# A change to a kernel

A Trainium2 kernel in raw Bass for eight cores. Each change is traced through the code before it is run; then its result is given, and at the end why.

## The reference

~~~python
import math
import jax, jax.numpy as jnp
from jax import lax
import numpy as np
D_MODEL = 1024
BATCH = 8
SEQ = 2048
DEPTH = 2
CHUNK = 64
N_MIXERS = 2
N_A = (DEPTH + 1) // 2
N_B = DEPTH // 2
GMLP_BLOCK = 128
D_GATE = 2 * D_MODEL
A_GROUPS = 8
A_GROUP_DIM = D_GATE // A_GROUPS
CONV_WIDTH = 3
D_FF = 4 * D_MODEL
LN_EPS = 1e-5
DEEPNORM_ALPHA = (2.0 * DEPTH) ** 0.25
DEEPNORM_BETA = (8.0 * DEPTH) ** -0.25
kernel_name = "hybrid_sgu_shortconv_deepnorm_trunk"
def layer_norm(x, g, b):
    xf = x.astype(jnp.float32)
    mu = jnp.mean(xf, axis=-1, keepdims=True)
    var = jnp.mean(jnp.square(xf - mu), axis=-1, keepdims=True)
    y = (xf - mu) * lax.rsqrt(var + LN_EPS) * g.astype(jnp.float32) + b.astype(jnp.float32)
    return y.astype(x.dtype)
def spatial_gating_mixer(x, w_in, b_in, v_g, v_b, w_s, b_s, w_out, b_out):
    bsz, seq, _ = x.shape
    h = jax.nn.gelu(x @ w_in + b_in, approximate=False)
    u, v = h[..., :D_GATE], h[..., D_GATE:]
    v = layer_norm(v, v_g, v_b)
    v = v.reshape(bsz, seq // GMLP_BLOCK, GMLP_BLOCK, A_GROUPS, A_GROUP_DIM)
    chunk_id = jnp.arange(GMLP_BLOCK) // CHUNK
    mask = chunk_id[:, None] >= chunk_id[None, :]
    w = jnp.where(mask[None], w_s, jnp.zeros_like(w_s))
    v = jnp.einsum('gts,bnsgc->bntgc', w, v) + b_s.T[None, None, :, :, None]
    y = u * v.reshape(bsz, seq, D_GATE)
    return y @ w_out + b_out
def short_conv_mixer(x, w_in, conv_w, w_out):
    bch = x @ w_in
    b_gate = bch[..., :D_MODEL]
    c_gate = bch[..., D_MODEL:2 * D_MODEL]
    h = bch[..., 2 * D_MODEL:]
    h = c_gate * h
    h = lax.conv_general_dilated(
        h, conv_w[:, None, :].astype(h.dtype),
        window_strides=(1,), padding=[(CONV_WIDTH - 1, 0)],
        dimension_numbers=('NWC', 'WIO', 'NWC'),
        feature_group_count=D_MODEL)
    return (b_gate * h) @ w_out
def squared_relu_mlp(x, w1, w2):
    return jnp.square(jax.nn.relu(x @ w1)) @ w2
def setup_inputs(seed: int = 0) -> dict:
    key = jax.random.key(seed)
    ks = jax.random.split(key, 20)
    f32 = jnp.float32
    nrm = lambda k, shape, scale: jax.random.normal(k, shape, f32) * scale
    x = jax.random.normal(ks[0], (BATCH, SEQ, D_MODEL), f32)
    ln_g = 1.0 + nrm(ks[1], (DEPTH, 2, D_MODEL), 0.02)
    ln_b = nrm(ks[2], (DEPTH, 2, D_MODEL), 0.02)
    a_w_in = nrm(ks[3], (N_A, D_MODEL, 2 * D_GATE), D_MODEL ** -0.5)
    a_b_in = nrm(ks[4], (N_A, 2 * D_GATE), 0.02)
    a_v_g = 1.0 + nrm(ks[5], (N_A, D_GATE), 0.02)
    a_v_b = nrm(ks[6], (N_A, D_GATE), 0.02)
    a_w_s = nrm(ks[7], (N_A, A_GROUPS, GMLP_BLOCK, GMLP_BLOCK), GMLP_BLOCK ** -0.5)
    a_b_s = 1.0 + nrm(ks[8], (N_A, A_GROUPS, GMLP_BLOCK), 0.02)
    a_w_out = nrm(ks[9], (N_A, D_GATE, D_MODEL), DEEPNORM_BETA * D_GATE ** -0.5)
    a_b_out = nrm(ks[10], (N_A, D_MODEL), 0.02)
    b_w_in = nrm(ks[11], (N_B, D_MODEL, 3 * D_MODEL), D_MODEL ** -0.5)
    b_conv = nrm(ks[12], (N_B, CONV_WIDTH, D_MODEL), CONV_WIDTH ** -0.5)
    b_w_out = nrm(ks[13], (N_B, D_MODEL, D_MODEL), DEEPNORM_BETA * D_MODEL ** -0.5)
    mlp_w1 = nrm(ks[14], (DEPTH, D_MODEL, D_FF), D_MODEL ** -0.5)
    mlp_w2 = nrm(ks[15], (DEPTH, D_FF, D_MODEL), DEEPNORM_BETA * D_FF ** -0.5)
    return {"x": x, "ln_g": ln_g, "ln_b": ln_b,
            "a_w_in": a_w_in, "a_b_in": a_b_in, "a_v_g": a_v_g, "a_v_b": a_v_b,
            "a_w_s": a_w_s, "a_b_s": a_b_s, "a_w_out": a_w_out, "a_b_out": a_b_out,
            "b_w_in": b_w_in, "b_conv": b_conv, "b_w_out": b_w_out,
            "mlp_w1": mlp_w1, "mlp_w2": mlp_w2}
def reference(x, ln_g, ln_b, a_w_in, a_b_in, a_v_g, a_v_b, a_w_s, a_b_s, a_w_out,
              a_b_out, b_w_in, b_conv, b_w_out, mlp_w1, mlp_w2):
    alpha = jnp.asarray(DEEPNORM_ALPHA, x.dtype)
    for i in range(DEPTH):
        j = i // N_MIXERS
        if i % N_MIXERS == 0:
            mix = spatial_gating_mixer(x, a_w_in[j], a_b_in[j], a_v_g[j], a_v_b[j],
                                       a_w_s[j], a_b_s[j], a_w_out[j], a_b_out[j])
        else:
            mix = short_conv_mixer(x, b_w_in[j], b_conv[j], b_w_out[j])
        x = layer_norm(alpha * x + mix, ln_g[i, 0], ln_b[i, 0])
        x = layer_norm(alpha * x + squared_relu_mlp(x, mlp_w1[i], mlp_w2[i]),
                       ln_g[i, 1], ln_b[i, 1])
    return x
~~~

## The kernel

This version passes the check below. Parts that the changes do not touch are left out, as marked.

~~~python
from contextlib import ExitStack
import numpy as np
import concourse.bass as bass
import concourse.mybir as mybir
from concourse.bass_utils import run_bass_kernel_spmd
F32 = mybir.dt.float32
BF16 = mybir.dt.bfloat16
AF = mybir.ActivationFunctionType
ALU = mybir.AluOpType
D = 1024
SEQ = 2048
NB = 8
TH = 1024
NT = TH // 128
ALPHA = float((2.0 * 2) ** 0.25)
EPS = 1e-5
ENGINES = ("pe", "act", "dve", "pool", "sp")
GEMM = 0.2165
# ... lines 19 to 34 left out
        self.fn, cost, _ = alts[eng]
        self.held = False
        self.is_dma = is_dma
        self.stream = stream
        self.cost = cost
        self.xfer = xfer
        self.table = table
# ... lines 42 to 47 left out
class Prog:
# ... lines 49 to 54 left out
        self.bank_busy = {}
    def add(self, eng, fn, reads=(), writes=(), is_dma=False, stream=None, cost=0.2, xfer=0.0, table=None, lock=None):
        if lock is None:
            lock = eng == "pool" and not is_dma
        return self.record({eng: (fn, cost, lock)}, reads, writes, is_dma, stream, xfer, table)
    def either(self, alts, reads=(), writes=()):
# ... lines 61 to 89 left out
        for s_, _ in op.deps:
# ... lines 91 to 99 left out
    def schedule(self):
# ... lines 101 to 129 left out
        table = None
        left = len(self.ops)
        self.order = []
        while left:
# ... lines 134 to 178 left out
            if e == "act" and op.table is not None and op.table != table:
                c += 1.3
                table = op.table
# ... lines 182 to 233 left out
    def finalize(self):
        self.schedule()
        known = {e: {} for e in ENGINES}
        for op in self.order:
# ... lines 238 to 249 left out
            for k, (v, src) in sorted(need.items(), key=lambda kv: -kv[1][1].fin):
# ... lines 251 to 256 left out
                if k[0] == "dma":
                    op.waits.append(("dma", src.stream, v))
                else:
                    src.signal = True
                    op.waits.append(("eng", src, None))
# ... lines 262 to 269 left out
    def emit_engine(self, name, eng, sem_eng, sem_dma):
        for op in self.eng_ops[name]:
# ... lines 272 to 276 left out
            ins = op.fn(eng)
            if op.is_dma:
                ins.then_inc(sem_dma[op.stream], 16)
            elif op.signal:
                ins.then_inc(sem_eng[name], 1)
# ... lines 282 to 288 left out
def prepare_weights(inp):
# ... lines 290 to 296 left out
    wsm = np.concatenate([_fblocks(a_w_in[:, :2048]), _fblocks(b_w_in[:, :1024]), _fblocks(w1[0]), _fblocks(w1[1])], axis=0)
# ... lines 298 to 301 left out
    for cb in range(2):
        big.append(_tblock(a_w_out, 0, 2048, cb * 512))
    for l in range(2):
        for fh in range(2):
            for cb in range(2):
                big.append(_tblock(w2[l], fh * 2048, 2048, cb * 512))
    big.append(np.concatenate([_tblock(b_w_out, 0, 1024, 0), _tblock(b_w_out, 0, 1024, 512)], axis=1))
    for i in (1, 2):
        big.append(np.concatenate([_tblock(b_w_in, 0, 1024, i * 1024), _tblock(b_w_in, 0, 1024, i * 1024 + 512)], axis=1))
    wbig = np.ascontiguousarray(np.stack(big, axis=0))
# ... lines 312 to 320 left out
    rows = np.zeros((12, 1024), np.float32)
    ln_g = f(inp["ln_g"]); ln_b = f(inp["ln_b"])
    for l in range(2):
        for s in range(2):
            rows[l * 2 + s] = ln_g[l, s]
            rows[4 + l * 2 + s] = ln_b[l, s]
    rows[8] = f(inp["a_b_out"])[0]
    rows[9:11] = b_in[2048:].reshape(2, 1024)
    rows[11] = f(inp["a_b_s"])[0].reshape(1024)
    wsT = np.ascontiguousarray(f(inp["a_w_s"])[0].transpose(2, 0, 1).reshape(128, 1024))
    return {"wsm": wsm, "wbig": wbig, "cols": cols, "rows": rows, "wsT": wsT}
# ... lines 332 to 347 stand in the diff
def B_(i):
    return [("B", i, 0), ("B", i, 1)]
def X_(tt):
    return [("xres", tt, 0), ("xres", tt, 1)]
def build_nc(layers=(0, 1)):
    nc = bass.Bass("TRN2", target_bir_lowering=False)
    x_d = nc.dram_tensor("x", [SEQ, D], F32, kind="ExternalInput")
    wsm_d = nc.dram_tensor("wsm", [88, 128, 1024], F32, kind="ExternalInput")
    wbig_d = nc.dram_tensor("wbig", [15, 128, 8192], F32, kind="ExternalInput")
    cols_d = nc.dram_tensor("cols", [128, NCOLS], F32, kind="ExternalInput")
    rows_d = nc.dram_tensor("rows", [12, 1024], F32, kind="ExternalInput")
    wsT_d = nc.dram_tensor("wsT", [128, 1024], F32, kind="ExternalInput")
    out_d = nc.dram_tensor("out", [SEQ, D], F32, kind="ExternalOutput")
    x_ap = x_d.ap()
    out_ap = out_d.ap()
    wsm_ap = wsm_d.ap()
    wbig_ap = wbig_d.ap()
    def row_bc(r0, n, parts=128):
        return bass.AP(rows_d, r0, [[0, parts], [1, n]])
    es = ExitStack()
    with es:
        def sb(name, shape, dt):
            return es.enter_context(nc.sbuf_tensor(name, shape, dt))
        xres = sb("xres", [128, NT, D], F32)
        xT = sb("xT", [128, 8, TH], BF16)
        H = sb("H", [128, 16, TH], BF16)
        wbig = [sb(f"wbig{i}", [128, 16, 512], BF16) for i in range(4)]
        wsm = [sb(f"wsm{i}", [128, 8, 128], BF16) for i in range(NSM)]
        scrA = sb("scrA", [128, 2052], F32)
        scrB = [sb(f"scrB{i}", [128, 1024], F32) for i in range(2)]
        t1 = [sb(f"t1_{i}", [128, 512], F32) for i in range(2)]
        xball = sb("xball", [128, 3 * D], BF16)
        xb = ([xball[:, i * D:(i + 1) * D] for i in range(3)]
              + [scrB[i].bitcast(BF16)[:, j * D:(j + 1) * D] for i in range(2) for j in range(2)])
        xb_keys = [("xb", i) for i in range(3)] + [("B", i, j) for i in range(2) for j in range(2)]
        lnc = sb("lnc", [128, 2, D], F32)
# ... lines 384 to 387 left out
        ident = sb("ident", [128, 128], BF16)
        cols = sb("cols_sb", [128, NCOLS], F32)
        convst = sb("convst", [128, 8, 2], F32)
        st = [sb(f"st{i}", [128, 4, 6], F32) for i in range(2)]
        mv = [sb(f"mv{i}", [128, 2], F32) for i in range(2)]
        rs = [sb(f"rs{i}", [128, 1], F32) for i in range(2)]
        nm = [sb(f"nm{i}", [128, 1], F32) for i in range(2)]
        mhalf = sb("mhalf", [128, 1], F32)
        sel = sb("sel", [128, 1], F32)
        psum = [es.enter_context(nc.psum_tensor(f"ps{i}", [128, 512], F32)) for i in range(8)]
        vn = ([xres[:, i, :].bitcast(BF16) for i in range(4)] + [s_.bitcast(BF16)[:] for s_ in scrB]
              + [xres[:, 4 + i, :].bitcast(BF16) for i in range(2)])
        vn_keys = [X_(i) for i in range(4)] + [B_(0), B_(1), X_(4), X_(5)]
        vraw = [scrA[:, 0:2048], xres[:, 6:8, :].rearrange("p a b -> p (a b)")]
        vraw_keys = [[A_(q * 512, (q + 1) * 512) for q in range(4)], [[("xres", 6 + q // 2, q % 2)] for q in range(4)]]
# ... lines 403 to 409 stand in the diff
            assert not P.bank_busy.get(b, False)
            return b
        def use_sm(blk):
            slot = state["sm"] % NSM
            state["sm"] += 1
            P.add("pool", lambda e: e.dma_start(out=wsm[slot][:].rearrange("p a b -> p (a b)"), in_=wsm_ap[blk]),
                  writes=[("ws", slot)], is_dma=True, stream=("ws", slot), cost=0.55, xfer=0.52)
            return slot
        def use_big(blk):
            slot = state["big"] % 4
            state["big"] += 1
            for q in range(4):
                P.add("pool", lambda e, q=q: e.dma_start(
                    out=wbig[slot][:, 4 * q:4 * q + 4, :].rearrange("p a b -> p (a b)"),
                    in_=wbig_ap[blk][:, q * 2048:(q + 1) * 2048]),
                    writes=[("wb", slot, q)], is_dma=True, stream=("wb", slot, q), cost=0.55, xfer=1.05)
            return slot
        def load_x(h, tt, queue="sp"):
            r0 = (h * NT + tt) * 128
            P.add(queue, lambda e: e.dma_start(out=xres[:, tt, :], in_=x_ap[r0:r0 + 128, :]),
                  writes=X_(tt), is_dma=True, stream=("xr", tt, queue), cost=0.7, xfer=0.52)
        xb_plan = []
        def next_xb():
            if xb_plan:
                return xb_plan.pop(0)
            xs = state["xb"] % 3
            state["xb"] += 1
            return xs
        def cast_x(h, tt):
            xs = next_xb()
            assert all(x_ != xs for x_, _ in pend_T)
            if h == 1:
                r0 = (NT + tt) * 128
                P.add("pool", lambda e: e.dma_start(out=xb[xs], in_=x_ap[r0:r0 + 128, :]),
                      writes=[xb_keys[xs]], is_dma=True, stream=("xbl", xs), cost=0.55, xfer=0.52)
            else:
                P.add("dve", lambda e: e.tensor_copy(xb[xs], xres[:, tt, :]),
                      reads=X_(tt), writes=[xb_keys[xs]], cost=0.82)
            if h == 1 and tt in X_DMA:
                dma_T(xs, tt)
            else:
                pend_T.append((xs, tt))
        def dma_T(xs, tt):
            P.add("sp", lambda e: e.dma_start_transpose(out=xT[:, :, tt * 128:(tt + 1) * 128], in_=xb[xs]),
                  reads=[xb_keys[xs]], writes=[("xT", tt, 0), ("xT", tt, 1)], is_dma=True, stream=("xt", xs),
                  cost=0.7, xfer=0.8)
        def load_row(dst, key, r0, stream):
            P.add("sp", lambda e: e.dma_start(out=dst, in_=row_bc(r0, 1024)), writes=key, is_dma=True,
                  stream=stream, cost=0.4, xfer=0.8)
# ... lines 459 to 480 stand in the diff
            s = state["stat"] % 2
            state["stat"] += 1
            for i in range(2):
                P.add("dve", lambda e, i=i: e.bn_stats(st[s][:, i, :], z[:, i * 512:(i + 1) * 512]), reads=[zk[i]],
                      writes=[("st", s, i)], cost=0.65)
            P.add("dve", lambda e: e.bn_aggr(mv[s][:], st[s][:, 0:2, :]), reads=[("st", s, 0), ("st", s, 1)],
                  writes=[("mv", s)], cost=0.21)
            P.add("act", lambda e: e.activation(out=rs[s][:], in_=mv[s][:, 1:2], func=AF.Sqrt, bias=EPS),
                  reads=[("mv", s)], writes=[("rs", s)], cost=0.2, table="sqrt")
            P.add("dve", lambda e: e.reciprocal(rs[s][:], rs[s][:]), reads=[("rs", s)], writes=[("rs", s)], cost=0.17)
            out, ok = z, zk
            if mode == "final":
                o = state["ost"] % 2
                state["ost"] += 1
                out, ok = scrB[o][:], B_(o)
            P.add("dve", lambda e: e.scalar_tensor_tensor(out=z, in0=z, scalar=mv[s][:, 0:1], in1=lnc[:, 0, :],
                                                           op0=ALU.subtract, op1=ALU.mult),
                  reads=zk + [("mv", s), "lnc_g"], writes=zk, cost=1.22)
            P.add("dve", lambda e: e.scalar_tensor_tensor(out=out, in0=z, scalar=rs[s][:], in1=lnc[:, 1, :],
                                                           op0=ALU.mult, op1=ALU.add),
                  reads=zk + [("rs", s), "lnc_b"], writes=ok, cost=1.22)
            if mode == "final":
                r0 = (h * NT + tt) * 128
                P.add("sp", lambda e: e.dma_start(out=out_ap[r0:r0 + 128, :], in_=out), reads=ok, is_dma=True,
                      stream=("out", o), cost=0.4, xfer=0.52)
            else:
                xs = next_xb()
                assert all(x_ != xs for x_, _ in pend_T)
                P.either([("act", lambda e: e.activation(out=xb[xs], in_=z, func=AF.Copy), 1.06, False),
                          ("dve", lambda e: e.tensor_copy(xb[xs], z), 0.7, True)],
                         reads=zk, writes=[xb_keys[xs]])
                if on_pe:
# ... lines 513 to 518 stand in the diff
                _, bs, dc = slot
                e0, c0 = (dc // 4) * 8, (dc % 4) * 128
                w = [wbig[bs][:, e0 + kc, c0:c0 + 128] for kc in range(8)]
                wk = [("wb", bs, e0 // 4), ("wb", bs, e0 // 4 + 1)]
            else:
                w = [wsm[slot][:, kc, :] for kc in range(8)]
                wk = [("ws", slot)]
            def mm(e):
                ins = None
                for kc in range(8):
                    ins = e.matmul(psum[bk][:], w[kc], xT[:, kc, tb * 512:(tb + 1) * 512],
                                   start=(kc == 0), stop=(kc == 7))
                return ins
            P.add("pe", mm, reads=wk + [("xT", tb * 4 + i, q) for i in range(4) for q in range(2)],
                  writes=[("ps", bk)], cost=8 * GEMM)
            return bk
        todo = []
        def bias_banks():
            bks = [next_bank() for _ in range(4)]
            def mm(e):
                ins = None
                for q in range(4):
                    ins = e.matmul(psum[bks[q]][:], ones_bf[32 * q:32 * q + 32, :], bhl[32 * q:32 * q + 32, :],
                                   start=True, stop=False)
                return ins
            P.add("pe", mm, reads=["bhl", "ones"], writes=[("ps", b) for b in bks], cost=0.35)
            return bks
        def gemm_T(tt, slot, ent0, nk, src, src_keys, opened=None, between=None):
            bk = next_bank() if opened is None else opened
            for g in range(0, nk, 8):
                def mm(e, g=g):
                    ins = None
                    for kc in range(g, min(g + 8, nk)):
                        ins = e.matmul(psum[bk][:], src[:, kc, tt * 128:(tt + 1) * 128],
                                       wbig[slot][:, ent0 + kc, :],
                                       start=(kc == 0 and opened is None), stop=(kc == nk - 1))
                    return ins
                rd = [("wb", slot, q) for q in range((ent0 + g) // 4, (ent0 + g + 7) // 4 + 1)]
                rd += src_keys(g, min(g + 8, nk))
                P.add("pe", mm, reads=rd, writes=[("ps", bk)], cost=8 * GEMM)
                if between is not None:
                    for _ in range(between[g // 8]):
                        if todo:
                            fn, args = todo.pop(0)
                            fn(*args)
            return bk
        def h_keys(tt):
            return lambda a, b: [("H", kc, tt) for kc in range(a, b)]
        def x_keys(tt):
            return lambda a, b: [("xT", tt, 0), ("xT", tt, 1)]
        def f_groups(n, g0):
            out = [list(range(g0))]
            while out[-1][-1] < n - 1:
# ... lines 572 to 590 stand in the diff
              cost=0.4, xfer=0.04)
        for tt in range(4, NT):
            load_x(0, tt, "pool")
        P.add("dve", lambda e: e.memset(t1[0][:, 0:128], 1.0), writes=[("t1", 0)])
        P.add("pool", lambda e: e.affine_select(out=t1[0][:, 0:128], in_=t1[0][:, 0:128], pattern=[[-1, 128]],
                                                compare_op=ALU.is_equal, fill=0.0, base=0, channel_multiplier=1),
              reads=[("t1", 0)], writes=[("t1", 0)], cost=0.3)
        P.add("dve", lambda e: e.tensor_copy(ident[:], t1[0][:, 0:128]), reads=[("t1", 0)], writes=["ident"])
        P.add("dve", lambda e: e.tensor_copy(sel[:], t1[0][:, 0:1]), reads=[("t1", 0)], writes=["sel"], cost=0.1)
        for q in range(1, 4):
            P.add("dve", lambda e, q=q: e.tensor_tensor(sel[:], sel[:], t1[0][:, 32 * q:32 * q + 1], op=ALU.add),
# ... lines 602 to 604 left out
        def init_layer0():
            P.add("pool", lambda e: e.dma_start(out=wsT[:].rearrange("p a b -> p (a b)"), in_=wsT_d.ap()),
                  writes=["wsT"], is_dma=True, stream="c1", cost=0.7, xfer=0.52)
            P.add("dve", lambda e: e.memset(wsT[64:128, :, 0:64], 0.0), reads=["wsT"], writes=["wsT"], cost=0.5)
            load_row(lnc[:, 1, :], ["lnc_b"], 11 * 1024, "lncb")
# ... lines 610 to 612 left out
            for q in range(4):
                P.add("sp", lambda e, q=q: e.dma_start(out=scrA[32 * q:32 * q + 2, 0:512],
# ... lines 615 to 620 left out
            P.add("dve", lambda e: e.tensor_tensor(row, row, hi, op=ALU.subtract),
                  reads=B_(1) + bq, writes=ak, cost=0.7)
            P.add("dve", lambda e: e.tensor_tensor(hi, hi, row, op=ALU.subtract), reads=ak, writes=B_(1), cost=0.7)
            P.add("dve", lambda e: e.scalar_tensor_tensor(out=bhl[:], in0=hi, scalar=sel[:], in1=row,
                                                          op0=ALU.mult, op1=ALU.add),
                  reads=B_(1) + ak + ["sel"], writes=["bhl"], cost=0.75)
        def init_bias2(g0):
            bk = next_bank()
            def mm(e):
                ins = None
                for i in range(4):
                    ins = e.matmul(psum[bk][:, i * 128:(i + 1) * 128], ones_bf[:], wsT[:, g0 + i, :],
                                   start=True, stop=True)
                return ins
            P.add("pe", mm, reads=["ones", "wsT"], writes=[("ps", bk)], cost=0.24)
            for i in range(4):
                g = g0 + i
                for c in (2 * g, 2 * g + 1):
                    P.add("dve", lambda e, g=g, i=i, c=c: e.scalar_tensor_tensor(
                        out=bias2[:, c, :], in0=psum[bk][:, i * 128:(i + 1) * 128], scalar=cols[:, 32 + c:33 + c],
                        in1=lnc[:, 1, g * 128:(g + 1) * 128], op0=ALU.mult, op1=ALU.add),
                        reads=[("ps", bk), "cols", "lnc_b"], writes=[("bias2", c)], cost=0.35)
# ... lines 643 to 654 stand in the diff
                            out=H[:, fc, tb * 512:(tb + 1) * 512], in_=psum[bk][:], func=AF.Gelu,
# ... lines 656 to 662 stand in the diff
                    os_ = (use_big(BIG_BASE["a_out"]), use_big(BIG_BASE["a_out"] + 1))
                    def v_cb(tt, cb, bank):
                        r, rk = vraw[tt % 2], vraw_keys[tt % 2]
                        bk = gemm_T(tt, vs[cb // 2], (cb % 2) * 8, 8, xT, x_keys(tt), opened=bank)
                        P.add("act", lambda e: e.activation(
                            out=r[:, cb * 512:(cb + 1) * 512], in_=psum[bk][:], func=AF.Gelu),
                            reads=[("ps", bk)], writes=rk[cb], cost=0.6, table="gelu")
                    def v_stat(tt):
                        r, rk = vraw[tt % 2], vraw_keys[tt % 2]
                        s = state["stat"] % 2
                        state["stat"] += 1
                        for q in range(4):
                            P.add("dve", lambda e, q=q: e.bn_stats(st[s][:, q, :], r[:, q * 512:(q + 1) * 512]),
                                  reads=rk[q], writes=[("st", s, q)], cost=0.62)
                        P.add("dve", lambda e: e.bn_aggr(mv[s][:], st[s][:]), reads=[("st", s, q) for q in range(4)],
                              writes=[("mv", s)], cost=0.27)
                        P.add("dve", lambda e: e.tensor_scalar(rs[s][:], mv[s][:, 1:2], EPS, None, op0=ALU.add),
                              reads=[("mv", s)], writes=[("rs", s)], cost=0.17)
                        P.add("pool", lambda e: e.tensor_tensor(rs[s][:], rs[s][:], mhalf[:], op=ALU.pow),
                              reads=[("rs", s), "mhalf"], writes=[("rs", s)], cost=0.7)
                        P.add("act", lambda e: e.activation(out=nm[s][:], in_=mv[s][:, 0:1], func=AF.Copy, scale=-1.0),
                              reads=[("mv", s)], writes=[("nm", s)], cost=0.2)
                        P.add("act", lambda e: e.activation(out=nm[s][:], in_=nm[s][:], func=AF.Identity,
                                                            scale=rs[s][:]),
                              reads=[("nm", s), ("rs", s)], writes=[("nm", s)], cost=0.2)
                        return s
                    def v_norm(tt, s):
                        r, rk = vraw[tt % 2], vraw_keys[tt % 2]
                        P.either([("dve", lambda e: e.tensor_scalar(vn[tt], r, mv[s][:, 0:1], rs[s][:],
                                                                    op0=ALU.subtract, op1=ALU.mult), 1.35, True),
                                  ("act", lambda e: e.activation(out=vn[tt], in_=r, func=AF.Identity, scale=rs[s][:],
                                                                 bias=nm[s][:]), 2.1, False)],
                                 reads=sum(rk, []) + [("mv", s), ("rs", s), ("nm", s)], writes=vn_keys[tt])
                    def sgu(t0, n, c):
                        bk = next_bank()
                        w = n * 128
                        def mm(e):
                            ins = None
                            for i in range(n):
                                ins = e.matmul(psum[bk][:, i * 128:(i + 1) * 128],
                                               vn[t0 + i][:, c * 128:(c + 1) * 128],
                                               wsT[:, c // 2, :], start=True, stop=True)
                            return ins
# ... lines 706 to 741 left out
                    for tt in range(NT):
                        bks = bias_banks()
# ... lines 744 to 780 left out
                else:
# ... lines 782 to 784 left out
                    def f_dc(dc, tb):
# ... lines 786 to 808 left out
                        P.add("act", lambda e: e.activation(
                            out=scrB[1][:, cs * 512:(cs + 1) * 512], in_=scrA[:, lo:lo + 512], func=AF.Identity,
                            scale=cols[:, 48 + 16 + dc:48 + 17 + dc]),
                            reads=A_(lo, lo + 512) + ["cols"], writes=[("B", 1, cs)], cost=0.72)
                        for k in (1, 0):
                            P.add("dve", lambda e, k=k: e.scalar_tensor_tensor(
                                out=scrB[1][:, cs * 512:(cs + 1) * 512],
                                in0=scrA[:, lo - 2 + k:lo - 2 + k + 512],
                                scalar=cols[:, 48 + k * 8 + dc:48 + k * 8 + dc + 1],
                                in1=scrB[1][:, cs * 512:(cs + 1) * 512],
                                op0=ALU.mult, op1=ALU.add),
                                reads=A_(lo - 2 + k, lo - 2 + k + 512) + ["cols", ("B", 1, cs)],
                                writes=[("B", 1, cs)], cost=0.75)
                        P.add("dve", lambda e: e.tensor_tensor(
                            H[:, dc, tb * 512:(tb + 1) * 512], psum[bb_][:],
                            scrB[1][:, cs * 512:(cs + 1) * 512], op=ALU.mult),
                            reads=[("ps", bb_), ("B", 1, cs)],
                            writes=[("H", dc, tb * 4 + i) for i in range(4)], cost=0.69)
                    def t_b(tt, mode):
                        for cb in range(2):
                            bk = gemm_T(tt, bo, cb * 8, 8, H, h_keys(tt))
                            P.add("dve", lambda e, tt=tt, cb=cb, bk=bk: e.scalar_tensor_tensor(
                                out=xres[:, tt, cb * 512:(cb + 1) * 512], in0=xres[:, tt, cb * 512:(cb + 1) * 512],
# ... lines 832 to 838 stand in the diff
                            if tb == 0:
                                if pend_T:
# ... lines 841 to 849 stand in the diff
                        state["t1"] += 1
                        tk = [("t1", ts), ("t1h", ts)]
                        P.add("act", lambda e: e.activation(out=t1[ts][:], in_=psum[bk][:], func=AF.Relu),
                              reads=[("ps", bk)], writes=tk, cost=0.6)
                        hk = [("H", fc, tb * 4 + i) for i in range(4)]
                        hs = H[:, fc, tb * 512:(tb + 1) * 512]
# ... lines 856 to 865 stand in the diff
                                P.add("dve", lambda e, tt=tt, sl=sl, bk=bk: e.scalar_tensor_tensor(
                                    out=xres[:, tt, sl], in0=xres[:, tt, sl],
                                    scalar=ALPHA, in1=psum[bk][:], op0=ALU.mult, op1=ALU.add),
                                    reads=[("ps", bk), ("xres", tt, cb)], writes=[("xres", tt, cb)], cost=0.69)
                            else:
                                P.add("dve", lambda e, tt=tt, sl=sl, bk=bk: e.tensor_tensor(
# ... lines 872 to 878 stand in the diff
        flush_T()
        P.finalize()
        streams = list(P.dma_streams.keys())
        sem_eng = {e: es.enter_context(nc.semaphore(f"s_{e}")) for e in ENGINES}
        sem_dma = {s_: es.enter_context(nc.semaphore("d_" + "_".join(str(t) for t in (s_ if isinstance(s_, tuple) else (s_,)))))
                   for s_ in streams}
        block = es.enter_context(nc.Block())
        @block.tensor
        def _(e):
            P.emit_engine("pe", e, sem_eng, sem_dma)
        @block.scalar
        def _(e):
            P.emit_engine("act", e, sem_eng, sem_dma)
        @block.vector
        def _(e):
            P.emit_engine("dve", e, sem_eng, sem_dma)
        @block.gpsimd
        def _(e):
            P.emit_engine("pool", e, sem_eng, sem_dma)
        @block.sync
        def _(e):
            P.emit_engine("sp", e, sem_eng, sem_dma)
# ... lines 901 to 928 left out
~~~

## The check

Each version is built for the chip and then run in the instruction-level simulator with its race detector on. The run must end, and the outputs must be finite and agree with the reference within bounds. A version can fail by a data race, a semaphore race, a deadlock, NaN or inf, wrong values, a read of memory that it has not written, or a refusal by the build. The simulator fills memory that was never written with NaN and refuses most reads of bytes that still belong to an earlier tile.

## Change 1, to the kernel above

~~~diff
--- before.py
+++ after.py
@@ -332,16 +332,18 @@
 SM_BASE = {"a_u": 0, "b_in": 16, "w1_0": 24, "w1_1": 56}
 BIG_BASE = {"a_v": 0, "a_out": 2, "w2_0": 4, "w2_1": 8, "b_out": 12, "b_in_c": 13, "b_in_h": 14}
 NCOLS = 73
-NSM = 7
+NSM = 8
 O_DMA = (0, 1, 2, 3, 4, 5)
 X_DMA = (0, 1, 2, 3, 4, 5, 6, 7)
 B_DMA = (0, 1, 2)
 M_DMA = (0, 1, 2, 3, 4, 5, 6, 7)
 KEEP_O = 3
+KEEP_B = 2
 GROUPS = ((0, 2), (2, 2), (4, 2), (6, 2))
 V_SPREAD = ((0, 0, 0, 0), (0, 0, 0, 0), (0, 0, 0, 2), (2, 2, 2, 2), (2, 2, 2, 2), (2, 2, 2, 2), (2, 2, 2, 2), (2, 2, 2, 2))
 SPREAD = ((2, 2), (2, 2), (1, 2), (1, 2), (1, 2), (1, 2), (2, 1), (0, 0))
-G0 = 7
+G0 = 8
+G_START = 6
 A_ATOMS = [0, 2, 512, 514, 1024, 1026, 1028, 1536, 1540, 2048, 2052]
 def A_(lo, hi):
     return [("A", a) for a, b in zip(A_ATOMS, A_ATOMS[1:]) if a < hi and b > lo]
@@ -403,7 +405,6 @@
         P = Prog()
         state = {"bank": 0, "sm": 0, "big": 0, "t1": 0, "xb": 0, "stat": 0, "ost": 0, "t1s": 0, "csb": 0}
         pend_T = []
-        todo_x = []
         def next_bank():
             b = state["bank"] % 8
             state["bank"] += 1
@@ -459,22 +460,23 @@
         def load_ln_consts(idx):
             load_row(lnc[:, 0, :], ["lnc_g"], idx * 1024, "lncg")
             load_row(lnc[:, 1, :], ["lnc_b"], (4 + idx) * 1024, "lncb")
+        def do_T(xs, tt, bks):
+            def tr(e):
+                ins = None
+                for c in range(8):
+                    ins = e.matmul(psum[bks[c // 4]][:, (c % 4) * 128:(c % 4 + 1) * 128],
+                                   xb[xs][:, c * 128:(c + 1) * 128], ident[:], start=True, stop=True)
+                return ins
+            P.add("pe", tr, reads=[xb_keys[xs], "ident"], writes=[("ps", bks[0]), ("ps", bks[1])], cost=0.5)
+            for q in range(2):
+                P.add("act", lambda e, q=q: e.activation(
+                    out=xT[:, 4 * q:4 * q + 4, tt * 128:(tt + 1) * 128],
+                    in_=psum[bks[q]][:].rearrange("p (c t) -> p c t", c=4), func=AF.Copy),
+                    reads=[("ps", bks[q])], writes=[("xT", tt, q)], cost=0.6)
         def flush_T(keep=0, upto=NT):
             while len(pend_T) > keep and pend_T[0][1] <= upto:
                 xs, tt = pend_T.pop(0)
-                bks = (next_bank(), next_bank())
-                def tr(e, xs=xs, bks=bks):
-                    ins = None
-                    for c in range(8):
-                        ins = e.matmul(psum[bks[c // 4]][:, (c % 4) * 128:(c % 4 + 1) * 128],
-                                       xb[xs][:, c * 128:(c + 1) * 128], ident[:], start=True, stop=True)
-                    return ins
-                P.add("pe", tr, reads=[xb_keys[xs], "ident"], writes=[("ps", bks[0]), ("ps", bks[1])], cost=0.5)
-                for q in range(2):
-                    P.add("act", lambda e, q=q, tt=tt, bks=bks: e.activation(
-                        out=xT[:, 4 * q:4 * q + 4, tt * 128:(tt + 1) * 128],
-                        in_=psum[bks[q]][:].rearrange("p (c t) -> p c t", c=4), func=AF.Copy),
-                        reads=[("ps", bks[q])], writes=[("xT", tt, q)], cost=0.6)
+                do_T(xs, tt, (next_bank(), next_bank()))
         def emit_ln(h, tt, mode, on_pe):
             z = xres[:, tt, :]
             zk = X_(tt)
@@ -513,6 +515,48 @@
                     pend_T.append((xs, tt))
                 else:
                     dma_T(xs, tt)
+        def end_columns(tt, slot):
+            for c0 in (0, 256):
+                bk = next_bank()
+                def mm(e, c0=c0, bk=bk):
+                    ins = None
+                    for kc in range(16):
+                        ins = e.matmul(psum[bk][:, 0:256], H[:, kc, tt * 128:(tt + 1) * 128],
+                                       wbig[slot][:, kc, c0:c0 + 256], start=(kc == 0), stop=(kc == 15))
+                    return ins
+                P.add("pe", mm, reads=[("wb", slot, q) for q in range(4)] + [("H", kc, tt) for kc in range(16)],
+                      writes=[("ps", bk)], cost=8 * GEMM)
+                z = xres[:, tt, 512 + c0:768 + c0]
+                P.add("dve", lambda e, z=z, bk=bk: e.tensor_tensor(z, z, psum[bk][:, 0:256], op=ALU.add),
+                      reads=[("ps", bk), ("xres", tt, 1)], writes=[("xe", c0)], cost=0.4)
+        def end_ln(tt):
+            z = xres[:, tt, :]
+            s = state["stat"] % 2
+            state["stat"] += 1
+            keys = [("xres", tt, 0), ("xres", tt, 0), ("xe", 0), ("xe", 256)]
+            for i in range(4):
+                P.add("dve", lambda e, i=i: e.bn_stats(st[s][:, i, :], z[:, i * 256:(i + 1) * 256]), reads=[keys[i]],
+                      writes=[("st", s, i)], cost=0.35)
+            P.add("dve", lambda e: e.bn_aggr(mv[s][:], st[s][:]), reads=[("st", s, q) for q in range(4)],
+                  writes=[("mv", s)], cost=0.27)
+            P.add("act", lambda e: e.activation(out=rs[s][:], in_=mv[s][:, 1:2], func=AF.Sqrt, bias=EPS),
+                  reads=[("mv", s)], writes=[("rs", s)], cost=0.2, table="sqrt")
+            P.add("dve", lambda e: e.reciprocal(rs[s][:], rs[s][:]), reads=[("rs", s)], writes=[("rs", s)], cost=0.17)
+            o = state["ost"] % 2
+            r0 = (NT + tt) * 128
+            zk = [[("xres", tt, 0)], [("xe", 0), ("xe", 256)]]
+            for q in range(2):
+                P.add("dve", lambda e, q=q: e.scalar_tensor_tensor(
+                    out=z[:, q * 512:(q + 1) * 512], in0=z[:, q * 512:(q + 1) * 512], scalar=mv[s][:, 0:1],
+                    in1=lnc[:, 0, q * 512:(q + 1) * 512], op0=ALU.subtract, op1=ALU.mult),
+                    reads=[("mv", s), "lnc_g"], writes=zk[q], cost=0.69)
+            for q in range(2):
+                cl = slice(q * 512, (q + 1) * 512)
+                P.add("dve", lambda e, cl=cl: e.scalar_tensor_tensor(
+                    out=scrB[o][:, cl], in0=z[:, cl], scalar=rs[s][:], in1=lnc[:, 1, cl], op0=ALU.mult, op1=ALU.add),
+                    reads=zk[q] + [("rs", s), "lnc_b"], writes=[("B", o, q)], cost=0.69)
+                P.add("sp", lambda e, cl=cl: e.dma_start(out=out_ap[r0:r0 + 128, cl], in_=scrB[o][:, cl]),
+                      reads=[("B", o, q)], is_dma=True, stream=("out", 2 + q), cost=0.4, xfer=0.26)
         def gemm_F(slot, tb):
             bk = next_bank()
             if isinstance(slot, tuple):
@@ -572,19 +616,86 @@
                 a = out[-1][-1] + 1
                 out.append(list(range(a, min(a + 2, n))))
             return out
-        def f_phase(blocks, evac):
+        def f_phase(blocks, evac, meanwhile=()):
             for gi, grp in enumerate(f_groups(len(blocks), G0)):
                 slots = {i: use_sm(blocks[i]) for i in grp}
                 for tb in range(2):
+                    opened = {}
+                    if gi == 0 and tb == 1:
+                        for i in grp[:2]:
+                            opened[i] = next_bank()
+                            part_F(slots[i], opened[i], 512, 896)
+                        flush_T()
                     for k, i in enumerate(grp):
-                        bk = gemm_F(slots[i], tb)
+                        if i in opened:
+                            bk = opened[i]
+                            part_F(slots[i], bk, 896, 1024)
+                        else:
+                            bk = gemm_F(slots[i], tb)
                         evac(i, tb, bk, gi == 0 and tb == 0)
-                        if gi == 0 and tb == 0 and k in (1, 2, 3, 4):
-                            flush_T(keep=max(0, len(pend_T) - 1))
-                            if todo_x:
-                                cast_x(0, todo_x.pop(0))
+                        if gi == 0 and tb == 0:
+                            if k < len(meanwhile):
+                                meanwhile[k]()
+                            elif k - len(meanwhile) < 4 and k > 0:
+                                flush_T(keep=max(0, len(pend_T) - 1))
                     if gi == 0 and tb == 0:
-                        flush_T()
+                        flush_T(keep=1)
+        def part_F(slot, bk, c0, c1):
+            b0 = c0 // 512 * 512
+            def mm(e):
+                ins = None
+                for kc in range(8):
+                    ins = e.matmul(psum[bk][:, c0 - b0:c1 - b0], wsm[slot][:, kc, :], xT[:, kc, c0:c1],
+                                   start=(kc == 0), stop=(kc == 7))
+                return ins
+            P.add("pe", mm, reads=[("ws", slot)] + [("xT", i, q) for i in range(c0 // 128, c1 // 128) for q in range(2)],
+                  writes=[("ps", bk)], cost=8 * (c1 - c0) / 512 * GEMM + 0.02)
+        def f_start(blocks, evac):
+            groups = f_groups(len(blocks), G_START)
+            slots = {i: use_sm(blocks[i]) for i in groups[0]}
+            def transpose(bks=None):
+                xs, tt = pend_T.pop(0)
+                do_T(xs, tt, bks or (next_bank(), next_bank()))
+            for tt in range(3):
+                cast_x(0, tt)
+                transpose()
+            early = [next_bank(), next_bank(), next_bank()]
+            cast_x(0, 3)
+            for c0, c1 in ((0, 256), (256, 384)):
+                for i in range(2):
+                    part_F(slots[i], early[i], c0, c1)
+            transpose()
+            part_F(slots[2], early[2], 0, 384)
+            for i in groups[0]:
+                if i < 3:
+                    part_F(slots[i], early[i], 384, 512)
+                    evac(i, 0, early[i], True)
+                else:
+                    if i == 4:
+                        cast_x(0, 4)
+                        cast_x(0, 5)
+                        tb = (next_bank(), next_bank())
+                        transpose(tb)
+                    evac(i, 0, gemm_F(slots[i], 0), True)
+            cast_x(0, 6)
+            transpose(tb)
+            cast_x(0, 7)
+            fb = [(tb[1] + 1 + k) % 8 for k in range(len(groups[0]))]
+            assert not set(fb) & set(tb) and not any(P.bank_busy.get(b, False) for b in fb)
+            for tt in range(4, NT):
+                for k, i in enumerate(groups[0]):
+                    part_F(slots[i], fb[k], tt * 128, tt * 128 + 128)
+                    if tt == NT - 1:
+                        evac(i, 1, fb[k], True)
+                    if k == 1 and pend_T and tt > 4:
+                        transpose(tb)
+                if tt == 4:
+                    transpose(tb)
+            for grp in groups[1:]:
+                sl = {i: use_sm(blocks[i]) for i in grp}
+                for t_ in range(2):
+                    for i in grp:
+                        evac(i, t_, gemm_F(sl[i], t_), False)
         for tt in range(4):
             load_x(0, tt)
         P.add("sp", lambda e: e.dma_start(out=cols[:], in_=cols_d.ap()), writes=["cols"], is_dma=True, stream="c0",
@@ -643,12 +754,7 @@
         for h in range(2):
             for li, l in enumerate(layers):
                 last_layer = (li == len(layers) - 1)
-                if li == 0 and h == 0:
-                    for tt in range(7):
-                        cast_x(0, tt)
-                        if tt < 4:
-                            flush_T()
-                    todo_x.append(7)
+                meanwhile = ()
                 if l == 0:
                     def evac_u(fc, tb, bk, early):
                         P.add("act", lambda e: e.activation(
@@ -656,7 +762,7 @@
                             bias=cols[:, fc:fc + 1]),
                             reads=[("ps", bk), "cols"], writes=[("H", fc, tb * 4 + i) for i in range(4)], cost=0.69,
                             table="gelu")
-                    f_phase([SM_BASE["a_u"] + fc for fc in range(16)], evac_u)
+                    (f_start if h == 0 else f_phase)([SM_BASE["a_u"] + fc for fc in range(16)], evac_u)
                     if h == 0:
                         init_layer0()
                     vs = (use_big(BIG_BASE["a_v"]), use_big(BIG_BASE["a_v"] + 1))
@@ -832,7 +938,7 @@
                                 scalar=ALPHA, in1=psum[bk][:], op0=ALU.mult, op1=ALU.add),
                                 reads=[("ps", bk), ("xres", tt, cb)], writes=[("xres", tt, cb)], cost=0.69)
                         emit_ln(h, tt, mode, tt not in B_DMA)
-                        flush_T(keep=2)
+                        flush_T(keep=KEEP_B)
                     for tb in range(2):
                         for dc in range(8):
                             f_dc(dc, tb)
@@ -841,9 +947,9 @@
                                     flush_T(keep=len(pend_T) - 1)
                             elif dc % 2 == 1:
                                 t_b(dc // 2, "normal")
-                    for tt in range(4, NT):
+                    for tt in range(4, 6):
                         t_b(tt, "normal")
-                load_ln_consts(l * 2 + 1)
+                    meanwhile = [lambda: t_b(6, "normal"), lambda: t_b(7, "normal")]
                 for fh in range(2):
                     def evac_h(fc, tb, bk, early):
                         ts = state["t1"] % 2
@@ -856,10 +962,17 @@
                         P.either([("act", lambda e: e.activation(out=hs, in_=t1[ts][:], func=AF.Square), 0.63, False),
                                   ("dve", lambda e: e.tensor_tensor(hs, t1[ts][:], t1[ts][:], op=ALU.mult), 0.69,
                                    False)], reads=tk, writes=hk)
-                    f_phase([SM_BASE[f"w1_{l}"] + fh * 16 + fc for fc in range(16)], evac_h)
+                    f_phase([SM_BASE[f"w1_{l}"] + fh * 16 + fc for fc in range(16)], evac_h, meanwhile)
+                    meanwhile = ()
+                    if fh == 0:
+                        load_ln_consts(l * 2 + 1)
                     s01 = (use_big(BIG_BASE[f"w2_{l}"] + fh * 2), use_big(BIG_BASE[f"w2_{l}"] + fh * 2 + 1))
                     for tt in range(NT):
+                        ending = fh == 1 and last_layer and h == 1 and tt == NT - 1
                         for cb in range(2):
+                            if ending and cb == 1:
+                                end_columns(tt, s01[1])
+                                continue
                             bk = gemm_T(tt, s01[cb], 0, 16, H, h_keys(tt))
                             sl = slice(cb * 512, (cb + 1) * 512)
                             if fh == 0:
@@ -872,7 +985,10 @@
                                     xres[:, tt, sl], xres[:, tt, sl], psum[bk][:], op=ALU.add),
                                     reads=[("ps", bk), ("xres", tt, cb)], writes=[("xres", tt, cb)], cost=0.69)
                         if fh == 1:
-                            emit_ln(h, tt, "final" if last_layer else "normal", tt not in M_DMA)
+                            if ending:
+                                end_ln(tt)
+                            else:
+                                emit_ln(h, tt, "final" if last_layer else "normal", tt not in M_DMA)
                             if last_layer and h == 0:
                                 cast_x(1, tt)
                             flush_T(upto=tt - 2)
~~~

### Trace

1. The hunks in order.
 - Constants: `NSM` 7→8 (one more `wsm` buffer, 2048 bytes per partition), `G0` 7→8, new `G_START = 6`, `KEEP_B = 2`.
 - `todo_x` is removed.
 - The body of `flush_T` moves into `do_T(xs, tt, bks)`.
 - `end_columns` and `end_ln` are new: a split final tile with keys `("xe", 0)` and `("xe", 256)` and streams `("out", 2)` and `("out", 3)`.
 - `f_phase` gains `meanwhile` and two opened banks; `part_F` and `f_start` are new.
 - The prologue casts are removed, and `f_start` serves layer 0 at h=0.
 - `t_b(6)` and `t_b(7)` move into the MLP's first group. `load_ln_consts(l * 2 + 1)` moves behind that phase.
 - The last tile uses the new ending.

2. Space. Printed tensors in bytes per partition: xres 32768, xT 16384, H 32768, wbig 65536, wsm 16384, scrA 8208, scrB 8192, t1 4096, xball 6144, lnc 8192. Sum: 198672. ident, cols, convst, st, mv, rs, nm, mhalf and sel add 256+292+64+192+16+8+8+4+4 = 844, giving 199516. Lines 384 to 387 are left out. The uses show wsT 2048, ones_bf 256, bhl 1024 (bf16 for a bf16 matmul) and bias2 [128,16,128], at most 8192 in fp32. That gives 211036 against about 208 KiB, the usable size the Trainium skill's SBUF page gives. It fits even with the wide bias2, though the dtypes are inferred.

3. `f_start`, first tiles. `xb` starts at 0, so casts 0, 1, 2 take xs 0, 1, 2. With the bank counter at 0 their transposes take banks (0,1), (2,3), (4,5), and `early` = 6, 7, 0. Bank 0's transpose has its ACT reads recorded, so a busy test holds. `cast_x(0, 3)` takes xs 0, whose key orders it behind the first transpose. `part_F` covers columns 0–256 and 256–384 while tiles 0–2 are in xT; its key range is `range(c0 // 128, c1 // 128)` = 0,1 and then 2. Tile 3 transposes into banks 1, 2, and columns 384–512 follow.

4. Do several `start=True` groups in one bank destroy earlier columns? Each `part_F` runs kc 0..7 to the end before the next on that bank. The PSUM page states that `first_mm` clears bits, not data, over the bank. Finished columns keep their data and nothing accumulates on them later. `evac` reads all 512 columns only after 0–256, 256–384, 384–512 (or 0–384, 384–512). No column is unwritten.

5. Middle of `f_start`. i=3 takes bank 3. At i=4, casts 4 and 5 take xs 1 and 2, `tb` = (4, 5), tile 4 transposes there, and gemm i=4 takes bank 6, already evacuated. i=5 takes bank 7. Cast 6 takes xs 0 while `pend_T` holds (2,5), so the assert holds. Tile 5 transposes, then cast 7 takes xs 1 with (0,6) pending. `fb` = 6, 7, 0, 1, 2, 3, disjoint from {4, 5}; each has its reader recorded.

6. Last loop of `f_start`. tt=4: six `part_F` on columns 512–640, then tile 6 transposes. tt=5: at k=1, tile 7 transposes. tt=6: nothing pending. tt=7: columns 896–1024 land at 384–512, then `evac(i, 1, ...)`. Each xT tile is written in record order before its reader. Can a transpose take an open bank? All of them pass `tb`, so no. The counter stands at 16, and the next group takes bank 0 after its evacuation. Groups are 0–5, then five pairs: sixteen blocks, all covered.

7. Late binding. The functions run in `emit_engine`, after recording. `part_F` and `do_T` hold their values as parameters; `q`, `i`, `c0`, `bk`, `z`, `cl` are defaults where a loop changes them. The inner name `tb` in `f_start` is a local pair and `evac` receives literal 0 or 1. Nothing is rebound.

8. `f_phase` with `meanwhile`, layer 1. After `t_b(3)`, pend is [3]; after 4, [3,4]; after 5, `flush_T(keep=KEEP_B)` transposes 3. So `gemm_F(slots[0], 0)` finds tiles 0–3 written. After k=0, `t_b(6)` flushes 4; after k=1, `t_b(7)` flushes 5. k=2 flushes 6 and k=3 flushes 7. The sequence of `next_xb` and flush calls through `t_b(7)` is unchanged, so the plan in left-out lines meets the same states.

9. Does `evac_h` overwrite H that `t_b(6)` or `t_b(7)` still reads? At tb=0 it writes H columns 0–511, keys tiles 0–3. The two calls read `("H", kc, 6)` and `("H", kc, 7)`. The tb=1 evacuations are recorded afterwards and wait by key. `bo` is read before `use_big` for w2 is recorded. Their LN needs the old constants, and `load_ln_consts` now comes after the phase, before fh=1 uses the new ones. The move is consistent.

10. Opened banks at tb=1. `flush_T(keep=1)` leaves at most the newest tile, 7. `part_F(..., 512, 896)` reads tiles 4–6, all written. Banks n, n+1 stay open; the flush takes n+2, n+3; columns 896–1024 complete at k=0 and k=1 before evacuation. After layer 0's attention pend can hold only 6 and 7 if `O_DMA` works as its name says; k=1..3 clears them. That use is in left-out lines.

11. Eight slots with `G0 = 8`: group 0 holds slots for both halves, then four pairs reuse them. Each `use_sm` is recorded after the earlier readers, so key `("ws", slot)` orders overwrite and stream count.

12. `end_columns` at tt=7, h=1. It updates xres (7,1) in place but writes only `("xe", c0)`. Is an earlier reader of xres (7,1) left unordered? The fh=0 `scalar_tensor_tensor` wrote `("xres", 7, 1)` behind all older readers, including the LN cast on either engine; the new op reads that key, so it follows. Nothing uses (7,1) afterwards except `end_ln`, through the xe keys. The two c0 pieces are disjoint. Each bank receives one 256-column group of 16 matmuls, and DVE reads just those columns.

13. `end_ln`. Four `bn_stats` of 256 elements fill st[:, 0..3]. Subtraction writes `zk[q]`, ordered behind the statistics. `ost` is 8+7 = 15, so o=1: scrB[1] was last used by tile 5's output, and `("B", 1, q)` orders the overwrite behind that DMA. Columns 0–512 and 512–1024 are stored on streams used once each. Only one PSUM input appears per DVE op. Any final drain code is left out.

14. Forecast. No failure follows. The riskiest new access is the in-place xres (7,1) update under the xe keys, closed by `reads=[("ps", bk), ("xres", tt, 1)]` and by `end_ln` reading `("xe", 0), ("xe", 256)`. Remaining doubt lies in the unseen scheduler and the narrow SBUF margin. A pass is forecast.

Verdict before the run: it passes the check (chance of passing: 87 in 100).

### Result

The version passed the check. It also gave the right result on a Trainium2 chip.

## Why change 1 passed

A near version gave wrong values:

~~~text
output 0 (8, 2048, 1024): relative error 3.829e-02 (under 2e-2 is asked for); farthest at (6, 580, 692): -1.2085628509521484 for -0.25569164752960205
~~~

From that version to this one:

~~~diff
--- before.py
+++ after.py
@@ -339,9 +339,10 @@
 M_DMA = (0, 1, 2, 3, 4, 5, 6, 7)
 KEEP_O = 3
+KEEP_B = 2
 GROUPS = ((0, 2), (2, 2), (4, 2), (6, 2))
 V_SPREAD = ((0, 0, 0, 0), (0, 0, 0, 0), (0, 0, 0, 2), (2, 2, 2, 2), (2, 2, 2, 2), (2, 2, 2, 2), (2, 2, 2, 2), (2, 2, 2, 2))
 SPREAD = ((2, 2), (2, 2), (1, 2), (1, 2), (1, 2), (1, 2), (2, 1), (0, 0))
 G0 = 8
-G_START = 7
+G_START = 6
 A_ATOMS = [0, 2, 512, 514, 1024, 1026, 1028, 1536, 1540, 2048, 2052]
 def A_(lo, hi):
@@ -680,5 +681,6 @@
             transpose(tb)
             cast_x(0, 7)
-            fb = [next_bank() for _ in groups[0]]
+            fb = [(tb[1] + 1 + k) % 8 for k in range(len(groups[0]))]
+            assert not set(fb) & set(tb) and not any(P.bank_busy.get(b, False) for b in fb)
             for tt in range(4, NT):
                 for k, i in enumerate(groups[0]):
@@ -937,5 +939,5 @@
                                 reads=[("ps", bk), ("xres", tt, cb)], writes=[("xres", tt, cb)], cost=0.69)
                         emit_ln(h, tt, mode, tt not in B_DMA)
-                        flush_T(keep=2)
+                        flush_T(keep=KEEP_B)
                     for tb in range(2):
                         for dc in range(8):
~~~

The easiest place to break is the last loop of `f_start`. Its banks `fb` stay open from tile 4 to tile 7 while tiles 6 and 7 are transposed into `tb`.

Sixteen `next_bank()` calls precede it, and `tb` is (4, 5). `fb = [(tb[1] + 1 + k) % 8 for k in range(len(groups[0]))]` gives 6, 7, 0, 1, 2, 3, and the assert checks that they are disjoint. Six open banks plus two fill all eight, which is why `G_START` is 6.

In the near version `G_START = 7`, so seventeen calls come first and `[next_bank() for _ in groups[0]]` gives 1 to 7. Banks 4 and 5 belong to blocks 3 and 4. Their tile 4 columns are written, then `if tt == 4: transpose(tb)` overwrites both whole banks, and tile 7's transpose does so again at tt=5, k=1. Later tiles' columns of these two blocks are written after that. So u is wrong in two blocks for tile 4, rows 512 to 639.

The message's farthest element, row 580, lies there. The `("ps", b)` keys order every access, which fits finite wrong values and no race. The rule, from the code, is that no other operation may overwrite a bank's finished columns between its first partial product and its evacuation. The PSUM page adds that `first_mm` clears bits, not data, so the column pieces survive each other.

The trace in hindsight. Steps 5 and 6 decided it: `fb` = 6, 7, 0, 1, 2, 3 against `tb` = (4, 5), and every transpose in the loop passing `tb`. Recounted, both hold, as does the counter of 16. No step's conclusion is false. Step 7's "literal 0 or 1" holds only for the first group: later groups pass `t_`, which is bound as an argument at the call, so nothing is rebound there either.

Step 14 named the in-place update of xres (7,1) as the riskiest access. The near run shows the bank choice to be the one that did break, and steps 5 and 6 had closed it.

Step 2 guessed the dtypes of left-out buffers. Step 10 took `O_DMA` at its name, and step 13 left any final drain open. The build, the simulator pass and the correct chip result settle these doubts for this version.

To carry over. When partial products stay in a PSUM bank across other work, list the open banks and every bank that work writes, with real counter values, and check that the two sets are disjoint until evacuation. A rotating bank counter does not ensure this.
